# A change to a kernel

A Trainium2 kernel in Tile. Each change is traced through the code before it is run; then its result is given, and at the end why.

## The inputs

From the reference program:

~~~python
D_MODEL = 1024
BATCH = 1
SEQ = 1024
DEPTH = 2
A_WIDTH = D_MODEL // 4
A_GROUPS = 4
A_KERNEL = 31
B_HEADS = 4
B_HEAD_DIM = D_MODEL // 16
B_WIDTH = B_HEADS * 2 * B_HEAD_DIM
C_WIDTH = D_MODEL // 4
C_HEADS = 4
C_HEAD_DIM = C_WIDTH // C_HEADS
CHUNK = 128
MIX_WIDTH = A_WIDTH + B_WIDTH + C_WIDTH
IN_WIDTH = 2 * A_WIDTH + 3 * B_WIDTH + 2 * C_WIDTH
FFN_DIM = ((8 * D_MODEL // 3 + 127) // 128) * 128
FFN_KERNEL = 3
ROPE_THETA = 10000.0
ATTN_BLOCK = 128
LN_EPS = 1e-5
DEEPNORM_ALPHA = (2 * DEPTH) ** 0.25
DEEPNORM_BETA = (8 * DEPTH) ** -0.25
kernel_name = "hybrid_conv_diffattn_gmlp_deepnorm"
_first_inputs = setup_inputs
_narrow_inputs = setup_inputs
~~~

The reference program's inputs, by name, type and shape:

~~~text
x: float32 [1, 1024, 1024]
c: float32 [1, 1024]
positions: int32 [1, 1024]
w_ada: float32 [2, 1024, 6144]
b_ada: float32 [2, 6144]
w_in: float32 [2, 1024, 2560]
b_in: float32 [2, 2560]
conv_a_w: float32 [2, 31, 256]
conv_a_b: float32 [2, 256]
gn_a_g: float32 [2, 256]
gn_a_b: float32 [2, 256]
lam_p: float32 [2, 4, 64]
subln_g: float32 [2, 128]
ln_c_g: float32 [2, 256]
ln_c_b: float32 [2, 256]
w_sp: float32 [2, 4, 128, 128]
b_sp: float32 [2, 4, 128]
w_out: float32 [2, 1024, 1024]
b_out: float32 [2, 1024]
w_up: float32 [2, 1024, 5632]
b_up: float32 [2, 5632]
conv_f_w: float32 [2, 3, 5632]
conv_f_b: float32 [2, 5632]
w_down: float32 [2, 2816, 1024]
b_down: float32 [2, 1024]
ln_g: float32 [2, 2, 1024]
ln_b: float32 [2, 2, 1024]
~~~

## The kernel

This version passes the check below. Parts that the changes do not touch are left out, as marked.

~~~python
import math
from collections import deque
from itertools import chain
from contextlib import ExitStack, nullcontext
import numpy as np
import concourse.bass as bass
import concourse.tile as tile
from concourse import mybir
from concourse.masks import make_identity
F32 = mybir.dt.float32
F32R = mybir.dt.float32r
BF16 = mybir.dt.bfloat16
# ... lines 13 to 15 left out
AX = mybir.AxisListType
P = 128
D = 1024
S = 1024
L = 2
KT = D // P
NT = S // P
FF = 2816
NF = FF // P
EPS = 1e-5
ALPHA = (2 * L) ** 0.25
NEG = -1.0e30
KA = (0, 1, 6, 7)
# ... lines 29 to 37 left out
ZT = {"a": 0, "g": 2, "q": 4, "k": 8}
class Trunk:
    def __init__(self, ctx, tc, a):
        self.tc, self.nc, self.a = tc, tc.nc, a
        self.bufs = {"Xa": 2, "Xb": 2, "Xc": 4, "Ya": 8, "Yb": 4, "Yc": 4, "Ra": 4, "Rb": 4, "tmp": 4, "raw": 3, "rows": 3}
        self.pages = ctx.enter_context(tc.tile_pool(name="pages", bufs=1))
        self.const = ctx.enter_context(tc.tile_pool(name="const", bufs=1))
        self.small = ctx.enter_context(tc.tile_pool(name="small", bufs=2))
# ... lines 46 to 49 left out
        self.bg = deque()
# ... lines 51 to 54 left out
    def page(self, tag, nm, dt=F32, shape=(P, 1024)):
        return self.pages.tile(list(shape), dt, tag=tag, name=self.nm(nm), bufs=self.bufs[tag])
    def psum(self, mm, bank, fill=0):
        if self.ps_ctx:
            self.ps_ctx.close()
        self.ps_ctx = ExitStack()
        self.ps = self.ps_ctx.enter_context(
            self.tc.tile_pool(name=self.nm("ps"), bufs=1, space=bass.MemoryType.PSUM, reuse_waits="tile"))
        self.psb = {"mm": mm, "bank": bank, "fill": fill}
    def mm(self, nm):
        return self.ps.tile([P, 1024], F32, tag="mm", name=self.nm(nm), bufs=self.psb["mm"])
    def bank(self, nm, tag="bank"):
        tag = tag if self.psb[tag] else "bank"
        return self.ps.tile([P, 512], F32, tag=tag, name=self.nm(nm), bufs=self.psb[tag])
    def sm(self, nm, shape, dt=F32, bufs=2):
        return self.small.tile(list(shape), dt, tag=nm, name=self.nm(nm), bufs=bufs)
    def cst(self, nm, shape, dt=F32):
        return self.const.tile(list(shape), dt, tag=nm, name=nm, bufs=1)
# ... lines 73 to 86 left out
    def mix(self, a, b):
        live = [a, b]
        while live:
            for g in list(live):
                try:
                    with self.tc.high_priority(offset=-600 if g is b else 0):
                        next(g)
                    yield
                except StopIteration:
                    live.remove(g)
    def drain_bg(self):
        self.pump(1 << 30)
    def split(self, hi, lo, src, lo_eng=None):
# ... lines 100 to 102 left out
    def mm3(self, ps, lh, ll, rh, rl, first, last):
        mm = self.nc.tensor.matmul
        mm(ps, lh, rh, start=first, stop=False)
        mm(ps, lh, rl, start=False, stop=False)
        mm(ps, ll, rh, start=False, stop=last)
# ... lines 108 to 118 left out
        for _ in range(3):
# ... lines 120 to 123 left out
    def col(self, l, nm, i=0, n=1):
        o = PC[nm] + i
        return self.pc[l][:, o:o + n]
# ... lines 127 to 155 left out
        self.d_k = [d(f"d_k{l}", [4, P, 2, S]) for l in range(L)]
# ... lines 157 to 162 left out
    def lam_cols(self):
# ... lines 164 to 167 left out
        pr = self.page("tmp", "lpr", shape=(P, L, 2, 64))
# ... lines 169 to 216 left out
    def mod_acc(self, l, idx):
        nc = self.nc
        tag, atag = self.mod_cfg
        acc = self.mod_tile[-1] if tag is None else self.page(atag, "macc")
        for k in range(KT):
            raw = self.mod_tile[k % (len(self.mod_tile) - 1)] if tag is None else self.page(tag, "wada")
# ... lines 223 to 230 left out
    def mod_col(self, l, idx, out):
        nc = self.nc
        acc = yield from self.mod_acc(l, idx)
        pb = self.bank("modp", "fill" if self.mod_cfg[0] else "bank")
# ... lines 235 to 256 left out
    def affine_cols(self, l, w):
        nc = self.nc
        sc, sh = self.modc[l, w, "sc"], self.modc[l, w, "sh"]
# ... lines 260 to 267 left out
    def mods(self, l, which):
        for w in (0, 1):
            if (l, w, "sh") not in self.modc:
                for nm in ("sh", "sc"):
                    self.modc[l, w, nm] = self.modc[l - 1, w, nm] if l else self.cst(f"{nm}{w}", [P, 8])
        for idx in which:
            w, kind = divmod(idx, 3)
            if kind == 0:
                yield from self.mod_col(l, idx, self.modc[l, w, "sh"])
            elif kind == 1:
                yield from self.mod_col(l, idx, self.modc[l, w, "sc"])
            else:
                yield from self.mod_row(l, idx, w)
# ... lines 281 to 287 left out
    def to_h(self, rows, H, half, sc, sh, w):
        nc = self.nc
        hi, lo = H
        sl = slice(half * 512, (half + 1) * 512)
# ... lines 292 to 296 left out
    def evac_h(self, pb, H, k, sl, sc, sh, mode):
        nc = self.nc
        hi, lo = H
# ... lines 300 to 324 left out
    def load_win(self, l, m, tag, lo_eng=None):
        nc = self.nc
        raw = self.page("raw", "win")
        nc.sync.dma_start(raw, self.a["w_fm"][l, m])
        hi, lo = self.page(tag, "wh", F32R), self.page(tag, "wl", F32R)
        self.split(hi, lo, raw, lo_eng)
        return hi, lo
    def proj(self, l, m, H, tag, lo_eng=None):
        return self.proj_mm(self.load_win(l, m, tag, lo_eng), H)
    def rotate(self, rot, ps, bias, scale):
        for b in range(4):
            src = slice((b ^ 1) * 32, (b ^ 1) * 32 + 32)
            self.nc.scalar.activation(out=rot[b * 32:b * 32 + 32], in_=ps[src], func=AF.Identity, bias=bias[src],
                                      scale=scale)
    def proj_fill(self, l, m, H, tag, z, bias, scale, rot):
        hi, lo = self.load_win(l, m, tag)
        for half in range(2):
            sl = slice(half * 512, (half + 1) * 512)
            pb = self.bank("prf", "fill")
            for k in range(KT):
                ks = slice(k * P, (k + 1) * P)
# ... lines 346 to 348 left out
    def proj_mm(self, w, H):
        hi, lo = w
        ps = self.mm("prj")
        for half in range(2):
            sl = slice(half * 512, (half + 1) * 512)
            for k in range(KT):
                ks = slice(k * P, (k + 1) * P)
                self.mm3(ps[:, sl], hi[:, ks], lo[:, ks], H[0][k][:, sl], H[1][k][:, sl], k == 0, k == KT - 1)
        return ps
    def conv_taps(self, l, y, acc, c):
        nc = self.nc
        w = lambda j: self.col(l, "caw", c * 31 + j)
        nc.vector.tensor_scalar(out=acc, in0=y, scalar1=w(30), scalar2=self.col(l, "cab", c), op0=ALU.mult, op1=ALU.add)
        yield
        for d in range(1, 31):
            nc.vector.scalar_tensor_tensor(out=acc[:, d:], in0=y[:, :S - d], scalar=w(30 - d), in1=acc[:, d:],
                                           op0=ALU.mult, op1=ALU.add)
            yield
    def group_norm(self, l, acc, O):
# ... lines 368 to 401 left out
        for c in range(2):
            ya = self.page(O + "c", "ya")
            for q in range(2):
# ... lines 405 to 407 left out
                nc.scalar.activation(out=ya[:, q * 512:(q + 1) * 512], in_=pb, func=AF.Silu,
                                     bias=self.col(l, "gnb", c), scale=self.col(l, "gng", c))
                yield
            self.ya.append(ya)
    def proj_tm(self, l, j, H, O, evac):
        nc = self.nc
        wh, wl = [], []
        for i in range(4):
            raw = self.page("raw", "wtm")
            nc.sync.dma_start(raw, self.a["w_tm"][l, j, i])
            hi, lo = self.page(O + "a", "vwh", F32R), self.page(O + "a", "vwl", F32R)
# ... lines 419 to 421 left out
        for tp in range(4):
            ps = self.mm("ptm")
            for tt in range(2):
                t = tp * 2 + tt
                ts_ = slice(t * P, (t + 1) * P)
# ... lines 427 to 446 left out
    def qk_head(self, l, h, H, O, pump, ws=(0, 1), fill=False):
        nc = self.nc
        if h == 0:
            self.trig = [self.page("rows", "trig") for _ in range(2)]
            for i in range(2):
                nc.sync.dma_start(self.trig[i], self.d_trig[i])
            self.qb = self.sm("qb", [P, 4], bufs=1)
            nc.vector.tensor_scalar(out=self.qb, in0=self.col(l, "bin", ZT["q"], 4), scalar1=0.125, scalar2=None,
                                    op0=ALU.mult)
        for w in ws:
            m = (ZT["q"], ZT["k"])[w] + h
            bias, scale = (self.qb[:, h:h + 1], 0.125) if w == 0 else (self.col(l, "bin", m), 1.0)
            rot = self.page("Rb", "rot")
            if fill:
                z = self.page("raw", "z")
                self.proj_fill(l, m, H, O + "b", z, bias, scale, rot)
            else:
                ps = self.proj(l, m, H, O + "b")
                z = self.page("tmp", "z")
                nc.scalar.activation(out=z, in_=ps, func=AF.Identity, bias=bias, scale=scale)
                self.rotate(rot, ps, bias, scale)
            nc.vector.tensor_tensor(out=z, in0=z, in1=self.trig[0], op=ALU.mult)
            nc.vector.tensor_tensor(out=rot, in0=rot, in1=self.trig[1], op=ALU.mult)
            nc.vector.tensor_tensor(out=z, in0=z, in1=rot, op=ALU.add)
            nc.scalar.copy(rot.bitcast(F32R), z)
            nc.vector.tensor_tensor(out=z, in0=z, in1=rot, op=ALU.subtract)
            for x, t in enumerate((rot, z)):
                nc.sync.dma_start((self.d_q, self.d_k)[w][l][h, :, x, :], t)
            self.pump(pump)
# ... lines 476 to 479 left out
        pb = self.bank("wspT")
# ... lines 481 to 489 left out
    def stage_c(self, l, H, O):
# ... lines 491 to 497 left out
        def evac(tp, ps):
# ... lines 499 to 516 left out
            nc.gpsimd.tensor_tensor(out=v, in0=v, in1=gb[:, 0:1, :].to_broadcast([P, 2, 256]), op=ALU.mult)
            nc.gpsimd.tensor_tensor(out=v, in0=v, in1=gb[:, 1:2, :].to_broadcast([P, 2, 256]), op=ALU.add)
            vh, vl = vhl[tp // 2]
            n = slice((tp % 2) * 2, (tp % 2) * 2 + 2)
# ... lines 521 to 524 left out
    def stage_c_tail(self, l, O, whl, uv, vhl):
        nc = self.nc
        yc = [self.page(O + "a", "yc", shape=(P, 4, 256)) for _ in range(2)]
        for h in range(4):
            pb = self.bank("sv")
            hs = slice(h * 64, (h + 1) * 64)
            for q in range(2):
                o = pb[:, q * 256:(q + 1) * 256]
                self.mm3(o, whl[:, 0, h * P:(h + 1) * P], whl[:, 1, h * P:(h + 1) * P], vhl[q][0][:, :, hs],
                         vhl[q][1][:, :, hs], True, True)
            for tp in range(4):
                nc.vector.scalar_tensor_tensor(
                    out=yc[tp // 2][:, (tp % 2) * 2:(tp % 2) * 2 + 2, hs],
                    in0=pb[:, tp * P:(tp + 1) * P].rearrange("p (t e) -> p t e", t=2),
                    scalar=self.col(l, "bsp", h), in1=uv[tp][:, :, hs], op0=ALU.add, op1=ALU.mult)
        self.yc = []
        for c in range(2):
            hi, lo = self.page(O + "a", "ych", F32R), self.page(O + "a", "ycl", F32R)
            for q in range(2):
                pb = self.bank("yct")
                qs = slice(q * 512, (q + 1) * 512)
                for j in range(4):
                    nc.tensor.transpose(pb[:, j * P:(j + 1) * P], yc[q][:, j, c * P:(c + 1) * P], self.ident)
                nc.scalar.copy(hi[:, qs], pb)
                nc.vector.tensor_tensor(out=lo[:, qs], in0=pb, in1=hi[:, qs].bitcast(F32), op=ALU.subtract)
            self.yc.append((hi, lo))
    def glu_gate(self, l, c, psg):
        sig = self.page("tmp", "sig")
        halves = psg if isinstance(psg, list) else [psg]
        n = S // len(halves)
        for i, p in enumerate(halves):
            self.nc.scalar.activation(out=sig[:, i * n:(i + 1) * n], in_=p, func=AF.Sigmoid,
                                      bias=self.col(l, "bin", ZT["g"] + c))
        return sig
    def glu(self, l, c, sig, psa, O):
        y = self.page(O + "c", "convy")
        self.nc.vector.scalar_tensor_tensor(out=y, in0=psa, scalar=self.col(l, "bin", ZT["a"] + c), in1=sig,
                                            op0=ALU.add, op1=ALU.mult)
        self.y.append(y)
        self.acc.append(self.page(O + "c", "convacc"))
    def za_first(self, l, O):
        return [self.load_win(l, ZT[z], O + "b", self.nc.vector) for z in "ga"]
    def stage1(self, l, H, O, pre):
        nc = self.nc
        self.y, self.acc = [], []
        ps = pre if l == 0 else [self.proj_mm(w, H) for w in pre]
        self.glu(l, 0, self.glu_gate(l, 0, ps[0]), ps[1], O)
        self.pump(4)
        sig = self.glu_gate(l, 1, ps[2] if l == 0 else self.proj(l, ZT["g"] + 1, H, O + "b", nc.vector))
# ... lines 574 to 580 stand in the diff
        self.glu(l, 1, sig, self.proj(l, ZT["a"] + 1, H, O + "b", nc.vector), O)
        self.bg.append(self.conv_taps(l, self.y[1], self.acc[1], 1))
        cst = self.stage_c(l, H, O)
        self.qk_head(l, 0, H, O, 15)
        self.stage_c_tail(l, O, *cst)
        self.drain_bg()
        gn = self.group_norm(l, self.acc, O)
        grow = self.gate_row(l, 0)
        self.woA = []
        for h in range(1, 3):
            for w in range(2):
                if h == 1:
                    self.woA.append(self.scaled_wout(l, KA[len(self.woA)], grow, self.page(O + "a", "wout")))
                self.qk_head(l, h, H, O, 0, (w,))
                for _ in range(5):
                    next(gn, None)
            if h == 1:
                stk = self.load_stacks(l, 0)
        for _ in gn:
            pass
# ... lines 601 to 613 stand in the diff
            hi, lo = self.page(O + "a", "yah", F32R), self.page(O + "a", "yal", F32R)
            self.split(hi, lo, self.ya[c])
            self.lhsA.append((hi, lo))
        self.lhsA += self.yc
    def scaled_wout(self, l, k, grow, raw):
        self.nc.sync.dma_start(raw, self.a["w_out"][l, k * P:(k + 1) * P, :])
        self.nc.gpsimd.tensor_tensor(out=raw, in0=raw, in1=grow, op=ALU.mult)
        return raw
    def load_wout(self, l, k, O, grow, raw):
        return self.split_wout(O, self.scaled_wout(l, k, grow, raw))
    def split_wout(self, O, raw):
        nc = self.nc
        hi, lo = self.page(O + "b", "woh", F32R), self.page(O + "c", "wol", F32R)
        self.split(hi, lo, raw)
        return hi, lo
    def gab(self, l, g, i):
        return self.d_gab[l, g, i * KT:(i + 1) * KT].rearrange("k p -> (k p)").partition_broadcast(P)
    def gate_row(self, l, g):
        row = self.page("rows", "grow")
        self.nc.sync.dma_start(row, self.gab(l, g, 0))
        return row
    def load_stacks(self, l, h, X=None):
        nc = self.nc
        if X is None:
            stk = []
            for tag, d in (("Ra", self.d_q), ("Rb", self.d_k)):
                for x in range(2):
                    t = self.page(tag, "stk", F32R)
                    nc.sync.dma_start(t.bitcast(F32), d[l][h, :, x, :])
                    stk.append(t)
            return stk
        q = self.page(X + "b", "stq", F32R, (P, 2, 1024))
        nc.sync.dma_start(q.bitcast(F32), self.d_q[l][h])
        k = self.page(X + "a", "stk", F32R, (P, 2, 1024))
        nc.sync.dma_start(k.bitcast(F32), self.d_k[l][h])
        return [q[:, 0], q[:, 1], k[:, 0], k[:, 1]]
    def load_vp(self, l, h):
        v = self.page("raw", "vp", shape=(P, NT, P))
        self.nc.sync.dma_start(v, self.d_v[l][h])
        return v
    def score(self, ps, stk, i):
        nc = self.nc
        w = (i + 1) * P
        isl = slice(i * P, (i + 1) * P)
        qh, ql, kh, kl = stk
        for c0 in range(0, w, 512):
            c1 = min(w, c0 + 512)
            for n, (q, k) in enumerate(((qh, kh), (ql, kh), (qh, kl))):
                for m in range(2):
                    ms = slice(m * 64, m * 64 + 64)
# ... lines 664 to 722 stand in the diff
            self.lhsB.append((self.page(O + "a", "ybh", F32R), self.page(O + "a", "ybL", F32R)))
        if h >= 2:
            hi, lo = self.lhsB[h - 2]
        for half in halves:
            hs = slice(half * 512, (half + 1) * 512)
            pb = self.bank("obt")
            for i in range(4):
                nc.tensor.transpose(pb[:, i * P:(i + 1) * P], ot[:, half * 4 + i, :], self.ident)
            nc.scalar.activation(out=(yb if h < 2 else hi)[:, hs], in_=pb, func=AF.Identity, scale=self.subs[l])
            if h >= 2:
                nc.vector.scalar_tensor_tensor(out=lo[:, hs], in0=pb, scalar=self.subs[l], in1=hi[:, hs].bitcast(F32),
                                               op0=ALU.mult, op1=ALU.subtract)
        if h < 2:
            nc.sync.dma_start(self.d_yb[l][h], yb)
    def load_yb(self, l, h, O):
        raw = self.page(O + "a", "ybr")
        self.nc.sync.dma_start(raw, self.d_yb[l][h])
# ... lines 740 to 792 stand in the diff
            self.nc.sync.dma_start(x, self.d_xb[t])
        else:
            self.nc.sync.dma_start(x, self.a["x"][0, t * P:(t + 1) * P, :])
            self.nc.gpsimd.tensor_tensor(out=x, in0=x, in1=ab, op=ALU.add)
        return x
    def out_group(self, lhs, w, r, after=None, tiles=range(NT), new=False):
        nc = self.nc
        for t in tiles:
            ts_ = slice(t * P, (t + 1) * P)
            ps = self.mm("og")
            for n in range(2):
                ns = slice(n * 512, (n + 1) * 512)
                for k in range(len(lhs)):
                    self.mm3(ps[:, ns], lhs[k][0][:, ts_], lhs[k][1][:, ts_], w[k][0][:, ns], w[k][1][:, ns], k == 0,
                             k == len(lhs) - 1)
            if new:
                nc.scalar.copy(r[t], ps)
            else:
# ... lines 811 to 839 stand in the diff
        nl, nw = (l, 1) if w == 0 else (l + 1, 0)
        sc, sh = self.modc[nl, nw, "sc"], self.modc[nl, nw, "sh"]
        def after(t):
            self.ln_rows(r[t], w == 0 and t >= 4)
            if w == 0:
                nc.sync.dma_start(self.d_r[l][t], r[t])
            if t % 4 == 3:
                if w:
                    self.to_h(r, H, t // 4, sc, sh, w)
                else:
                    (self.comb_late if t < 4 else self.comb_early)(r, H, sc, sh)
        self.out_group(lhs, wts, r, after, (4, 5, 6, 7, 0, 1, 2, 3) if w == 0 else range(NT))
        return H
    def parts(self, tag, n, dt=F32R):
        out = []
        for _ in range(4 // n):
            t = self.page(tag, "comb", dt, (P, n, 512))
            out += [t[:, i] for i in range(n)]
        return out
    def alloc_comb(self, X, Y):
        H = {}
        for n in ("B22", "T3"):
            t = self.page(X + "a", "comb", F32R, (P, 8, 512))
            H[n] = [[t[:, i] for i in range(4)], [t[:, i] for i in range(4, 8)]]
        low = [self.parts(X + "b", 4) for _ in range(2)]
        H["B11"] = [self.parts(X + "c", 2), self.parts(X + "c", 2)]
        H["B21"] = [self.parts(Y + "a", 2), self.parts(Y + "a", 2)]
        H["T1"] = [self.parts(Y + "a", 2), low[0]]
        H["T2"] = [self.parts(Y + "a", 2), low[1]]
        H["f12"] = self.parts(Y + "b", 2, F32)
        H["T4"] = [self.parts(Y + "b", 2), self.parts(Y + "b", 2)]
        return H
    def comb_in(self, r, half, q, sc, sh, out):
        pb = self.bank("tr")
        for j in range(4):
            self.nc.tensor.transpose(pb[:, j * P:(j + 1) * P], r[half * 4 + j][:, q * P:(q + 1) * P], self.ident)
        self.nc.scalar.activation(out=out, in_=pb, func=AF.Identity, scale=sc[:, q:q + 1], bias=sh[:, q:q + 1])
    def comb_split(self, o, k, src, eng):
        self.nc.scalar.copy(o[0][k], src)
        eng.tensor_tensor(out=o[1][k], in0=src, in1=o[0][k].bitcast(F32), op=ALU.subtract)
    def comb_early(self, r, H, sc, sh):
        nc = self.nc
        H["f3"] = self.parts("tmp", 2, F32)
        H["f22"] = self.parts("tmp", 2, F32)
        for k in range(4):
            self.comb_in(r, 1, k + 4, sc, sh, H["f22"][k])
        for k in range(4):
            self.comb_in(r, 1, k, sc, sh, H["f12"][k])
    def comb_late(self, r, H, sc, sh):
        nc = self.nc
        f = self.parts("Rb", 2, F32) + self.parts("Rb", 2, F32)
# ... lines 891 to 895 left out
        for q in range(4):
            self.comb_in(r, 0, q, sc, sh, f[q])
# ... lines 898 to 915 left out
    def residual(self, l, r, tag):
        nc = self.nc
        ag, ab = self.page(tag, "ag"), self.page(tag, "ab")
# ... lines 919 to 954 left out
        self.ffw, self.ffcc, self.ffcorr = w, cc, corr
    def load_up(self, l, f, g, v):
        self.nc.sync.dma_start(g, self.a["w_up_t"][l, f])
        self.nc.sync.dma_start(v, self.a["w_up_t"][l, NF + f])
        half = lambda t: (t[:, 0:512], t[:, 512:1024])
# ... lines 960 to 965 left out
    def up_first(self, l, c):
        nc = self.nc
        self.up_w = {}
        a11, a12, a21, a22 = self.load_up(l, 0, self.page("raw", "wug"), self.page("raw", "wuv"))
        s = self.page("raw", "wus")
        s1, s2 = s[:, 0:512], s[:, 512:1024]
        tt = nc.vector.tensor_tensor
        tt(out=s1, in0=a21, in1=a22, op=ALU.add)
        tt(out=s2, in0=s1, in1=a11, op=ALU.subtract)
        self.usplit(2, a12, "rows")
        tt(out=a12, in0=a12, in1=s2, op=ALU.subtract)
        self.usplit(3, a12, c)
        self.usplit(1, a11, c)
        self.usplit(5, s1, "rows")
        self.usplit(6, s2, c)
        tt(out=a21, in0=a11, in1=a21, op=ALU.subtract)
        self.usplit(7, a21, c)
        self.up_a22 = a22
    def product(self, ps, H, n, more=False):
        w = self.up_w[n]
        hi, lo = H[{1: "B11", 2: "B21", 3: "B22", 4: "T4", 5: "T1", 6: "T2", 7: "T3"}[n]]
        mm = self.nc.tensor.matmul
        for k in range(4):
            ks = slice(k * P, (k + 1) * P)
# ... lines 990 to 992 left out
    def up_phase(self, l, H, A):
# ... lines 994 to 1002 left out
        raws = [self.page("raw", "wu") for _ in range(3)] + [self.page("tmp", "wu")]
        mods = iter(())
        if l == 0:
            self.mod_cfg = (None, None)
            self.mod_tile = wa + [self.page("rows", "macc")]
            later = self.mods(1, (1, 0, 2, 3, 4, 5))
            mods = chain(self.mods(0, (5,)), later)
# ... lines 1010 to 1028 left out
        for f in range(NF + 1):
            run, nxt = f < NF, f + 1 < NF
# ... lines 1031 to 1120 left out
    def load_act(self, l, f, hi, lo):
        raw = self.page("Ra" if f < 2 else "tmp", "actr")
# ... lines 1123 to 1125 left out
    def load_wdown(self, l, f, hi, lo, grow):
        nc = self.nc
        raw = self.page("raw", "wdn")
# ... lines 1129 to 1132 left out
    def ffn(self, l, H, A, O):
# ... lines 1134 to 1136 left out
        with self.tc.manual_schedule(engines={nc.tensor.engine, nc.scalar.engine, nc.vector.engine}):
            self.up_phase(l, H, A)
        self.psum(3, 2)
        pages = lambda tag, n: [self.page(tag, "dn", F32R) for _ in range(n)]
        ya, xc = pages(A + "a", 8), pages(O + "c", 4)
        xa = []
        for _ in range(2):
# ... lines 1144 to 1147 left out
        for _ in range(2):
# ... lines 1149 to 1151 left out
        grow = self.gate_row(l, 1)
# ... lines 1153 to 1155 left out
        for j, n in enumerate(sizes):
            last = j == len(sizes) - 1
            acts, wts = (xb, xc) if j == 0 else sets[j % 2]
            lhs = [self.load_act(l, f0 + i, acts[2 * i], acts[2 * i + 1]) for i in range(n)]
# ... lines 1160 to 1172 left out
            else:
                self.drain_bg()
                if l + 1 < L:
                    for ww in range(2):
                        self.affine_cols(l + 1, ww)
                    pre = self.za_first(l + 1, A)
# ... lines 1179 to 1182 left out
    def start(self, H, O):
        nc, a = self.nc, self.a
        hi, lo = H
        sc, sh = self.modc[0, 0, "sc"], self.modc[0, 0, "sh"]
        ws = [None] * 3
        ps = [self.mm("za") for _ in range(2)]
# ... lines 1189 to 1194 left out
        def stage_in(k):
            x = self.page("Ra", "xk", shape=(P, NT, P))
            wa = [self.page(tag, "wada0", shape=(P, 4, 2, P)) for tag in (O + "b", "rows")]
# ... lines 1198 to 1200 left out
            if k == 0:
                for i, m in enumerate((ZT["g"], ZT["a"], ZT["g"] + 1)):
                    ws[i] = self.load_win(0, m, O + "a", nc.vector if i == 1 else None)
            acc = self.page("raw" if k else "Rb", "macc0", shape=(P, P))
            for j in range(KT):
                cj, wj = self.cact[:, j:j + 1], wa[j // 4][:, j % 4]
                nc.tensor.matmul(pm[:, 2 * k:2 * k + 1], wj[:, 0], cj, start=False, stop=j == KT - 1,
                                 skip_group_check=True)
                if j == 0:
                    nc.vector.tensor_scalar(out=acc, in0=wj[:, 1], scalar1=cj, scalar2=None, op0=ALU.mult)
                else:
                    nc.vector.scalar_tensor_tensor(out=acc, in0=wj[:, 1], scalar=cj, in1=acc, op0=ALU.mult, op1=ALU.add)
            nc.tensor.matmul(pm[:, 2 * k + 1:2 * k + 2], acc, self.ones, start=False, stop=True, skip_group_check=True)
            for i, out in enumerate((sh, sc)):
                self.mark = nc.vector.tensor_scalar(out=out[:, k:k + 1], in0=pm[:, 2 * k + i:2 * k + i + 1],
                                                    scalar1=self.col(0, "bada", i * 8 + k), scalar2=float(i),
                                                    op0=ALU.add, op1=ALU.add)
            for half in range(2):
                pb = self.bank("tr")
                for j in range(4):
                    nc.tensor.transpose(pb[:, j * P:(j + 1) * P], x[:, half * 4 + j, :], self.ident)
                self.evac_h(pb, H, k, slice(half * 512, (half + 1) * 512), sc, sh, "ad")
        def za(k):
            for i in range(3):
                for half in range(2):
                    sl = slice(half * 512, (half + 1) * 512)
                    ks = slice(k * P, (k + 1) * P)
                    self.mm3(ps[i][:, sl] if i < 2 else pz[half], ws[i][0][:, ks], ws[i][1][:, ks], hi[k][:, sl],
                             lo[k][:, sl], k == 0, k == KT - 1)
        stage_in(0)
        for k in range(KT):
            if k + 1 < KT:
                stage_in(k + 1)
            za(k)
            if k >= 3:
                with self.tc.high_priority(offset=-200):
                    for _ in range(3):
                        next(rope, None)
        for _ in rope:
            pass
        return ps + [pz]
    def run(self):
        self.modc = {}
        self.mod_cfg = ("Ra", "Rb")
        self.psum(2, 3, 1)
        self.setup()
        for _ in self.mods(0, ()):
            pass
        X, Y = "X", "Y"
        H = self.alloc_h(X)
        pre = self.start(H, Y)
        for l in range(L):
            self.l = l
# ... lines 1254 to 1261 stand in the diff
                H, pre = nxt
        self.ps_ctx.close()
_INS = ("x", "positions", "c_t", "pcol", "prow", "rope_c", "w_ada", "w_fm", "w_tm", "lam_p", "w_sp", "w_out",
        "w_up_t", "w_down", "ln_g", "ln_b", "w_ada0", "x_k")
def _layout(inp):
    f = {k: np.asarray(v) for k, v in inp.items()}
    cols = lambda v: v.reshape(v.shape[:-1] + (v.shape[-1] // P, P)).swapaxes(-1, -2)
    pcol = []
    for l in range(L):
        caw = f["conv_a_w"][l].reshape(31, 2, P).transpose(2, 1, 0).reshape(P, 62)
        bada = cols(f["b_ada"][l])
        bi = f["b_in"][l]
        binc = np.concatenate([cols(bi[:1536]), cols(bi[1536:])], axis=1)
        cfw = f["conv_f_w"][l].reshape(3, 44, P).transpose(2, 0, 1).reshape(P, 132)
        lncol = lambda v: v.reshape(2, 8, P).transpose(2, 0, 1).reshape(P, 16)
        parts = [bada, binc, caw, cols(f["conv_a_b"][l]), cols(f["gn_a_g"][l]), cols(f["gn_a_b"][l]),
                 cols(f["subln_g"][l]), f["b_sp"][l].T, cols(f["b_up"][l]), cfw, cols(f["conv_f_b"][l]),
                 lncol(f["ln_g"][l]), lncol(f["ln_b"][l]), cols(f["b_out"][l]), cols(f["b_down"][l])]
        pcol.append(np.concatenate(parts, axis=1))
    w_in = f["w_in"]
    fm = w_in[:, :, :1536].reshape(L, KT, P, 12, P).transpose(0, 3, 2, 1, 4).reshape(L, 12, P, 1024)
    tm = w_in[:, :, 1536:].reshape(L, 4, 2, P, 2, 512).transpose(0, 4, 1, 3, 2, 5).reshape(L, 2, 4, P, 1024)
    up = f["w_up"].reshape(L, KT, P, 44, P).transpose(0, 3, 2, 1, 4).reshape(L, 44, P, 1024)
    prow = np.concatenate([f["b_in"][:, 1536:2560], f["ln_c_g"], f["ln_c_b"]], axis=1)
    half = np.arange(P) % 32
# ... lines 1287 to 1289 left out
    out.update(c_t=f["c"][0].reshape(KT, P).T, pcol=np.stack(pcol), prow=prow, rope_c=np.stack([inv[half], sign], axis=1),
               w_fm=fm, w_tm=tm, w_up_t=up,
               w_ada0=f["w_ada"][0, :, :2 * D].reshape(KT, P, 2, KT, P).transpose(3, 1, 0, 2, 4),
               x_k=f["x"][0].reshape(NT, P, KT, P).transpose(2, 1, 0, 3))
# ... lines 1294 to 1297 left out
def kernel(**inputs):
    import concourse.bacc as bacc
    from concourse.bass_utils import run_bass_kernel_spmd
    nc = bacc.Bacc("TRN2", target_bir_lowering=False, num_devices=1)
    arrays, aps = {}, {}
    for name, v in _layout(inputs).items():
        arrays[f"in_{name}"] = v
        aps[name] = nc.dram_tensor(f"in_{name}", v.shape, mybir.dt.from_np(v.dtype), kind="ExternalInput").ap()
# ... lines 1306 to 1310 left out
~~~

## The check

Each version is built for the chip and then run in the instruction-level simulator with its race detector on. The run must end, and the outputs must be finite and agree with the reference within bounds. A version can fail by a data race, a semaphore race, a deadlock, NaN or inf, wrong values, a read of memory that it has not written, or a refusal by the build. The simulator fills memory that was never written with NaN and refuses most reads of bytes that still belong to an earlier tile. Tile gives a tile its slot at its first write; tiles of one tag take their slots in the order in which the code first writes them, while other ready work may be reordered; a deadlock over slots is found when the kernel is built.

## Change 1, to the kernel above

~~~diff
--- before.py
+++ after.py
@@ -574,7 +574,7 @@
         self.drain_bg()
         if l == 0:
             self.mod_cfg = ("Rb", "Rb")
-            self.bg.append(self.mix(self.mods(0, (2, 4)), self.conv_taps(l, self.y[0], self.acc[0], 0)))
+            self.bg.append(self.mix(self.mods(0, (2,)), self.conv_taps(l, self.y[0], self.acc[0], 0)))
         else:
             self.bg.append(self.conv_taps(l, self.y[0], self.acc[0], 0))
         self.stage_v(l, H, O)
@@ -601,13 +601,14 @@
         self.lhs_a(O)
         vp = self.load_vp(l, 0)
         self.lhsB, self.lhs0, self.wB = [], [], []
-        self.at = O + "c"
-        att = self.attention(l, self.X, O, stk, vp, grow)
         self.qk_head(l, 3, H, O, 0, (0,))
-        next(att)
-        self.qk_head(l, 3, H, O, 0, (1,), True)
-        self.at = self.X + "c"
-        return att, grow
+        wk = self.load_win(l, ZT["k"] + 3, O + "b")
+        self.wA = []
+        with self.tc.manual_schedule(engines={nc.tensor.engine, nc.scalar.engine, nc.vector.engine}):
+            r = self.attention(l, H, self.X, O, stk, vp, grow, wk)
+        self.psum(3, 2)
+        self.up_first(l, O + "c")
+        return r, self.lhsB, self.wB[2:]
     def lhs_a(self, O):
         self.lhsA = []
         for c in range(2):
@@ -664,59 +665,79 @@
                     nc.tensor.matmul(ps[m][:, c0:c1], q[ms, isl], k[ms, c0:c1], start=n == 0, stop=n == 2 and c1 != w)
         for m in range(2):
             nc.tensor.matmul(ps[m][:, i * P:w], self.identb, self.maskb, start=False, stop=True)
-    def attn_unit(self, l, at, stk, vp, i, ot, ss):
-        nc = self.nc
-        w = (i + 1) * P
-        small = i < 4
-        sums = self.sm("sums", [P, 2], bufs=4)
-        mx = self.sm("mx", [P, 2], bufs=4)
-        if small:
-            ps2 = self.mm("sc")
+    def att_max(self, u):
+        nc = self.nc
+        w, ps = u["w"], u["ps"]
+        mx = u["mx"] = self.sm("mx", [P, 2], bufs=4)
+        if u["small"]:
+            nc.vector.tensor_reduce(out=mx, in_=u["ps2"].rearrange("p (m k) -> p m k", m=2)[:, :, :w], axis=AX.X,
+                                    op=ALU.max, negate=True)
+        else:
+            for m in range(2):
+                nc.vector.tensor_reduce(out=mx[:, m:m + 1], in_=ps[m][:, :w], axis=AX.X, op=ALU.max, negate=True)
+    def att_score(self, u, stk):
+        u["w"] = (u["i"] + 1) * P
+        u["small"] = u["i"] < 4
+        if u["small"]:
+            ps2 = u["ps2"] = self.mm("sc")
+            u["ps"] = [ps2[:, 0:512], ps2[:, 512:1024]]
+        else:
+            u["ps"] = [self.mm("sc"), self.mm("sc")]
+        self.score(u["ps"], stk, u["i"])
+    def att_exp(self, u):
+        nc = self.nc
+        w = u["w"]
+        if u["small"]:
             p2 = self.page("tmp", "p")
-            ps = [ps2[:, 0:512], ps2[:, 512:1024]]
-            pr = [p2[:, 0:512], p2[:, 512:1024]]
+            pr = u["p"] = [p2[:, 0:512], p2[:, 512:1024]]
         else:
-            ps = [self.mm("sc"), self.mm("sc")]
-            pr = [self.page("tmp", "p") for _ in range(2)]
-        self.score(ps, stk, i)
+            pr = u["p"] = [self.page("tmp", "p") for _ in range(2)]
+        sums = u["sums"] = self.sm("sums", [P, 2], bufs=4)
         for m in range(2):
-            if not small:
-                nc.vector.tensor_reduce(out=mx[:, m:m + 1], in_=ps[m][:, :w], axis=AX.X, op=ALU.max, negate=True)
-        if small:
-            nc.vector.tensor_reduce(out=mx, in_=ps2.rearrange("p (m k) -> p m k", m=2)[:, :, :w], axis=AX.X,
-                                    op=ALU.max, negate=True)
-        for m in range(2):
-            nc.scalar.activation(out=pr[m][:, :w], in_=ps[m][:, :w], func=AF.Exp, bias=mx[:, m:m + 1],
+            nc.scalar.activation(out=pr[m][:, :w], in_=u["ps"][m][:, :w], func=AF.Exp, bias=u["mx"][:, m:m + 1],
                                  accum_out=sums[:, m:m + 1])
-        rc = self.sm("rc", [P, 2], bufs=4)
+    def att_diff(self, l, u):
+        nc = self.nc
+        w, sums = u["w"], u["sums"]
+        rc = u["rc"] = self.sm("rc", [P, 2], bufs=4)
         nc.vector.reciprocal(out=rc, in_=sums)
         rho = self.sm("rho", [P, 1], bufs=4)
         nc.vector.tensor_scalar(out=rho, in0=rc[:, 1:2], scalar1=sums[:, 0:1], scalar2=self.nlam[l], op0=ALU.mult,
                                 op1=ALU.mult)
-        ad = pr[0]
-        self.unit_end = nc.vector.scalar_tensor_tensor(out=ad[:, :w], in0=pr[1][:, :w], scalar=rho, in1=ad[:, :w],
-                                       op0=ALU.mult, op1=ALU.add)
-        a = self.page(at, "at")
+        ad = u["p"][0]
+        nc.vector.scalar_tensor_tensor(out=ad[:, :w], in0=u["p"][1][:, :w], scalar=rho, in1=ad[:, :w], op0=ALU.mult,
+                                       op1=ALU.add)
+    def att_turn(self, u, at):
+        nc = self.nc
+        i, ad = u["i"], u["p"][0]
+        a = u["a"] = self.page(at, "at")
         for b0 in range(0, i + 1, 4):
             b1 = min(i + 1, b0 + 4)
             pb = self.bank("at")
             for j in range(b0, b1):
                 nc.tensor.transpose(pb[:, (j - b0) * P:(j - b0 + 1) * P], ad[:, j * P:(j + 1) * P], self.ident)
             nc.scalar.copy(a[:, b0 * P:b1 * P], pb[:, :(b1 - b0) * P])
+    def att_out(self, u):
+        nc = self.nc
+        i, vp, a = u["i"], u["vp"], u["a"]
         po = self.bank("pv")
         for j in range(i + 1):
             nc.tensor.matmul(po[:, 0:P], a[:, j * P:(j + 1) * P], vp[:, j, :], start=j == 0, stop=j == i)
-        o = ot[:, i, :]
-        nc.scalar.activation(out=o, in_=po[:, 0:P], func=AF.Identity, scale=rc[:, 0:1])
-        nc.scalar.activation(out=po[:, 256:384], in_=o, func=AF.Square, accum_out=ss[:, i:i + 1])
-    def head_end(self, l, h, O, ot, ss, halves=(0, 1)):
+        o = u["ot"][:, i, :]
+        nc.scalar.activation(out=o, in_=po[:, 0:P], func=AF.Identity, scale=u["rc"][:, 0:1])
+        nc.scalar.activation(out=po[:, 256:384], in_=o, func=AF.Square, accum_out=u["ss"][:, i:i + 1])
+    def head_norm(self, ot, ss, halves):
         nc = self.nc
         cs = slice(halves[0] * 4, halves[-1] * 4 + 4)
         nc.vector.tensor_scalar(out=ss[:, cs], in0=ss[:, cs], scalar1=1.0 / P, scalar2=None, op0=ALU.mult)
         self.rsqrt(ss[:, cs], ss[:, cs])
+    def head_scale(self, ot, ss, halves):
+        cs = slice(halves[0] * 4, halves[-1] * 4 + 4)
         o = ot[:, cs]
-        nc.vector.tensor_tensor(out=o, in0=o, in1=ss[:, cs].unsqueeze(2).to_broadcast([P, 4 * len(halves), P]),
-                                op=ALU.mult)
+        self.nc.vector.tensor_tensor(out=o, in0=o, in1=ss[:, cs].unsqueeze(2).to_broadcast([P, 4 * len(halves), P]),
+                                     op=ALU.mult)
+    def head_turn(self, l, h, O, ot, halves):
+        nc = self.nc
         if h < 2:
             yb = self.page("tmp", "yb")
         elif len(self.lhsB) < h - 1:
@@ -740,53 +761,140 @@
         hi, lo = self.page(O + "a", "ybh", F32R), self.page(O + "a", "ybL", F32R)
         self.split(hi, lo, raw)
         return hi, lo
-    def attention(self, l, H, O, stk, vp, grow):
-        pend = None
-        for h in range(4):
-            ot = self.page("rows", "ot", shape=(P, NT, P))
-            ss = self.sm("oss", [P, NT])
-            for n, i in enumerate((7, 6, 3, 5, 2, 4, 1, 0) if h < 3 else (7, 6, 5, 4, 0, 1, 2, 3)):
-                self.attn_unit(l, self.at, stk, vp, i, ot, ss)
-                if n == 1 and pend:
-                    self.head_end(*pend)
-                if h >= 1 and l == 0:
-                    if n == 0 and h == 1:
-                        self.mod_cfg = (None, None)
-                        mt = self.page(H + "a", "wada", shape=(P, 4, 1024))
-                        self.mod_tile = [mt[:, i] for i in range(4)]
-                        late = self.mods(0, (3,))
-                    with self.tc.issue_after(self.unit_end.ins):
-                        next(late, None)
-                if n == (1 if h else 4) and h + 1 < 4:
-                    nxt = self.load_stacks(l, h + 1, H)
-                    nvp = self.load_vp(l, h + 1)
-                k = {(2, 3): 0, (2, 5): 1, (2, 7): 2, (3, 0): 3}.get((h, n))
-                if k is not None:
-                    if k < 2:
-                        self.lhs0.append(self.load_yb(l, k, O))
-                    self.wB.append(self.load_wout(l, 2 + k, O, grow, self.page(O + "a", "wout")))
-                if h == 3 and n == 4:
-                    self.head_end(l, h, O, ot, ss, (1,))
-                yield
-            pend = (l, h, O, ot, ss)
-            stk, vp = nxt, nvp
-        self.head_end(*pend, (0,))
+    def key_chunks(self, l, h, H, w):
+        nc = self.nc
+        m = ZT["k"] + h
+        hi, lo = w
+        bias = self.col(l, "bin", m)
+        z, rot = self.page("raw", "z"), self.page("Rb", "rot")
+        for half in range(2):
+            sl = slice(half * 512, (half + 1) * 512)
+            pb = self.bank("prf", "fill")
+            for k in range(KT):
+                ks = slice(k * P, (k + 1) * P)
+                self.mm3(pb, hi[:, ks], lo[:, ks], H[0][k][:, sl], H[1][k][:, sl], k == 0, k == KT - 1)
+                if k == 3:
+                    yield
+            nc.scalar.activation(out=z[:, sl], in_=pb, func=AF.Identity, bias=bias)
+            self.rotate(rot[:, sl], pb, bias, 1.0)
+            yield
+        nc.vector.tensor_tensor(out=z, in0=z, in1=self.trig[0], op=ALU.mult)
+        nc.vector.tensor_tensor(out=rot, in0=rot, in1=self.trig[1], op=ALU.mult)
+        yield
+        nc.vector.tensor_tensor(out=z, in0=z, in1=rot, op=ALU.add)
+        nc.scalar.copy(rot.bitcast(F32R), z)
+        nc.vector.tensor_tensor(out=z, in0=z, in1=rot, op=ALU.subtract)
+        for x, t in enumerate((rot, z)):
+            nc.sync.dma_start(self.d_k[l][h, :, x, :], t)
+        yield
+    def fill_chunks(self, lhs, w, r, tiles, scale=1.0):
+        for t in tiles:
+            yield from self.out_fill_steps(lhs, w, r, t, scale)
+    def attention(self, l, H, X, O, stk, vp, grow, wk):
+        nc = self.nc
+        r = {}
+        order = (4, 5, 0, 1, 2, 3, 6, 7)
+        keys = self.key_chunks(l, 3, H, wk)
+        fillA = self.fill_chunks(self.lhsA, self.wA, r, order, 1.0 if l else ALPHA)
+        fill0 = self.fill_chunks(self.lhs0, self.wB, r, order)
+        raws = ab = pend = None
+        late = iter(())
+        def finish(u):
+            self.att_diff(l, u)
+        units = [(h, n, i) for h in range(4)
+                 for n, i in enumerate((7, 6, 3, 5, 2, 4, 1, 0) if h < 3 else (7, 6, 5, 4, 0, 1, 2, 3))]
+        prev = None
+        heads = {}
+        for g, (h, n, i) in enumerate(units):
+            if n == 0:
+                heads[h] = (self.page("rows" if h else "raw", "ot", shape=(P, NT, P)), self.sm("oss", [P, NT]))
+                if h:
+                    stk, vp = nxt, nvp
+            ot, ss = heads[h]
+            u = {"i": i, "vp": vp, "ot": ot, "ss": ss}
+            self.att_score(u, stk)
+            if prev:
+                self.att_diff(l, prev)
+            self.att_max(u)
+            if prev:
+                self.att_turn(prev, (O if g < 6 else X) + "c")
+            self.att_exp(u)
+            fills = keys if g < 6 else fillA if g < 24 else fill0
+            if g >= 8 or g < 6:
+                next(fills, None)
+            if prev:
+                self.att_out(prev)
+            if g >= 24:
+                next(fills, None)
+            if h and n == 1:
+                self.head_norm(*heads[h - 1], (0, 1))
+            if h and n == 2:
+                self.head_scale(*heads[h - 1], (0, 1))
+                self.head_turn(l, h - 1, O, heads[h - 1][0], (0, 1))
+            if h == 3 and n == 5:
+                self.head_norm(ot, ss, (1,))
+            if h == 3 and n == 6:
+                self.head_scale(ot, ss, (1,))
+                self.head_turn(l, h, O, ot, (1,))
+            if g == 4:
+                if l == 0:
+                    ab = self.page("rows", "ab")
+                    nc.sync.dma_start(ab, self.gab(0, 0, 1))
+                raws = self.page(X + "a", "wout", shape=(P, 4, 1024))
+                for k in range(len(self.woA), 4):
+                    self.woA.append(self.scaled_wout(l, KA[k], grow, raws[:, k - 2]))
+            if 4 <= g < 8:
+                self.wA.append(self.split_wout(O, self.woA[g - 4]))
+            if h == 0:
+                t = order[n]
+                r[t] = self.load_res(t, ab) if n >= 5 else None
+                if n == 5:
+                    for t in order[:5]:
+                        r[t] = self.load_res(t, ab)
+            if h == 1 and n == 0 and l == 0:
+                self.mod_cfg = (None, None)
+                mt = self.page(X + "a", "wada", shape=(P, 4, 1024))
+                self.mod_tile = [mt[:, j] for j in range(4)]
+                late = self.mods(0, (3, 4))
+            if n == (1 if h else 6) and h + 1 < 4:
+                nxt = self.load_stacks(l, h + 1, X)
+                nvp = self.load_vp(l, h + 1)
+            k = {(2, 3): 0, (2, 5): 1, (2, 7): 2, (3, 0): 3}.get((h, n))
+            if k is not None:
+                if k < 2:
+                    self.lhs0.append(self.load_yb(l, k, O))
+                self.wB.append(self.load_wout(l, 2 + k, O, grow, self.page(O + "a", "wout")))
+            next(late, None)
+            prev = u
+        self.att_diff(l, prev)
+        self.att_turn(prev, X + "c")
+        next(fill0, None)
+        self.att_out(prev)
+        self.head_norm(ot, ss, (0,))
+        for _ in fillA:
+            pass
+        for _ in fill0:
+            pass
+        self.head_scale(ot, ss, (0,))
+        self.head_turn(l, 3, O, ot, (0,))
         if l == 0:
             for _ in late:
                 pass
             self.affine_cols(0, 1)
-    def out_fill(self, lhs, w, r, tiles, scale=1.0):
-        nc = self.nc
-        for t in tiles:
-            ts_ = slice(t * P, (t + 1) * P)
-            for n in range(2):
-                ns = slice(n * 512, (n + 1) * 512)
-                pb = self.bank("of", "fill")
-                for k in range(len(lhs)):
-                    self.mm3(pb, lhs[k][0][:, ts_], lhs[k][1][:, ts_], w[k][0][:, ns], w[k][1][:, ns], k == 0,
-                             k == len(lhs) - 1)
-                nc.vector.scalar_tensor_tensor(out=r[t][:, ns], in0=r[t][:, ns], scalar=scale, in1=pb, op0=ALU.mult,
-                                               op1=ALU.add)
+        return r
+    def out_fill_steps(self, lhs, w, r, t, scale):
+        nc = self.nc
+        ts_ = slice(t * P, (t + 1) * P)
+        lhs = lhs[:4]
+        for n in range(2):
+            ns = slice(n * 512, (n + 1) * 512)
+            pb = self.bank("of", "fill")
+            for k in range(len(lhs)):
+                self.mm3(pb, lhs[k][0][:, ts_], lhs[k][1][:, ts_], w[k][0][:, ns], w[k][1][:, ns], k == 0,
+                         k == len(lhs) - 1)
+            nc.vector.scalar_tensor_tensor(out=r[t][:, ns], in0=r[t][:, ns], scalar=scale, in1=pb, op0=ALU.mult,
+                                           op1=ALU.add)
+            yield
     def load_res(self, t, ab):
         x = self.page("Ra" if t < 4 else "Rb", "r")
         if ab is None:
@@ -811,29 +919,6 @@
                 nc.vector.tensor_tensor(out=r[t], in0=ps, in1=r[t], op=ALU.add)
             if after:
                 after(t)
-    def stage3(self, l, H, O, att):
-        nc = self.nc
-        att, grow = att
-        raws = self.page(H + "a", "wout", shape=(P, 4, 1024))
-        for i in range(4 - len(self.woA)):
-            self.woA.append(self.scaled_wout(l, KA[len(self.woA)], grow, raws[:, i]))
-        wA = [self.split_wout(O, raw) for raw in self.woA]
-        ab = None
-        if l == 0:
-            ab = self.page("rows", "ab")
-            nc.sync.dma_start(ab, self.gab(0, 0, 1))
-        order = (4, 5, 0, 1, 2, 3, 6, 7)
-        r = {}
-        for t in order:
-            next(att)
-            r[t] = self.load_res(t, ab)
-        for _ in att:
-            pass
-        self.out_fill(self.lhsA, wA, r, order, 1.0 if l else ALPHA)
-        self.out_fill(self.lhs0, self.wB[:2], r, order)
-        self.psum(3, 2)
-        self.up_first(l, O + "c")
-        return r, self.lhsB, self.wB[2:]
     def boundary(self, l, w, lhs, wts, r, X):
         nc = self.nc
         H = self.alloc_h(X) if w else self.alloc_comb(X, "Y" if X == "X" else "X")
@@ -1254,8 +1339,7 @@
             if l:
                 self.psum(2, 3, 1)
             self.X = X
-            att = self.stage1(l, H, Y, pre)
-            r, lhsB, wB = self.stage3(l, X, Y, att)
+            r, lhsB, wB = self.stage1(l, H, Y, pre)
             H2 = self.boundary(l, 0, lhsB, wB, r, X)
             nxt = self.ffn(l, H2, Y, X)
             if nxt:
~~~

### Trace

1. The hunks, in order.
 - stage1: the background gate work drops index 4, leaving `self.mods(0, (2,))`.
 - stage1 end: `wk = self.load_win(...)` (tag Yb), `self.wA`, and a `manual_schedule` over tensor, scalar and vector around `attention`; then `psum(3, 2)` and `up_first`.
 - `attn_unit` is cut into `att_score`, `att_max`, `att_exp`, `att_diff`, `att_turn`, `att_out` (tags mm, tmp, bank, small, Yc/Xc).
 - `head_end` becomes `head_norm`, `head_scale`, `head_turn`.
 - `key_chunks` (raw, Rb, fill bank), `fill_chunks`, `out_fill_steps` (fill bank) and the new `attention` (rows, raw, Xa, Xb, Ra, Rb, Ya, Yb, Yc).
 - `stage3` is removed; `run` calls `stage1` directly.

2. Generator counts. `key_chunks` yields at `k == 3` and at the end of each half (4), once after the trig products, once after the DMAs: 6. It is stepped at g = 0..5, so the `d_k` write for head 3 is emitted at g=5; head 3's stacks load at h=2, n=1 (g=17). `fillA` yields 8 tiles × 2 = 16 and is stepped at g = 8..23. `fill0` is stepped twice in each of g = 24..31, also 16; later calls find it spent. Every product is issued once.

3. Operands of the fills. `woA` holds two pages from h==1; at g=4 `range(len(self.woA), 4)` adds k=2,3 into `raws[:, 0]` and `raws[:, 1]`. `wA` grows at g=4..7, and `fillA` first runs at g=8 with four entries. `lhsA` is two ya pairs plus two yc pairs, so `lhs[:4]` cuts nothing. `fill0` starts at g=24; `lhs0` got entries at g=19 and g=21, and `wB[0]`, `wB[1]` the same. `len(lhs)` is then 2, so the stop flag lands on k=1 and `wB[2:]` goes on to the boundary.

4. Is a residual read while it is None? `r[t] = ... if n >= 5 else None` puts None at n=0..4, and n=5 loads tiles 3, 4, 5, 0, 1, 2; n=6 and 7 load 6 and 7. First use is g=8. The scale is `1.0 if l else ALPHA` for A and 1.0 for the second group, as in the removed `stage3`.

5. Ra and Rb, four slots each. Head 0's stacks hold two of each until g=7's score. In Rb the key rot is first written at g=1 and its DMA is emitted at g=5, before the loads of that unit; r4 and r5 take the two non-stack slots, r6 and r7 wait for g=7's score. Those waits sit on DMAs and Pool, which are outside the manual set, and the score needs neither. In Ra, r3 and r0 fit and r1, r2 wait likewise. No cycle.

6. Tag rows, three slots: trig, trig, grow. Trig is last read by the keys step of g=4, which is emitted before `ab` is taken. Head 1's `ot` takes the other trig slot. Head 2's takes `ab`'s, whose last reader is r7's add. Head 3's, first written at g=25, takes head 1's slot, whose transposes were issued at g=18. Closed by putting head 0's `ot` in raw.

7. Tag raw, three slots: vp0, the key z (g=0 to 5), `ot` of head 0 (first written in `att_out` at g=1). The window pages are released by their splits. vp1 at g=6 takes z's slot; vp2 at g=9 takes vp0's, whose last reader is `att_out(prev)` at g=8; vp3 at g=17 takes that of head 0's `ot`, last read at g=10. `u["vp"]` keeps the right tile for a unit that finishes in the next head.

8. Xa, two slots. H is read until the keys' matmuls at g=3; `raws` comes at g=4 and `at` moves to Xc at g=6. The wada tile at g=8 follows `raws`, split by g=7. k1's stack (g=6) holds the other until g=15's score; k2 then takes it before g=16, k3 after g=23. PE stalls at the head change, but its earlier work does not need the new stack.

9. PSUM. `psum(2, 3, 1)` is 2×2 + 3 + 1 = 8 banks. Large units use both mm slots; `att_score(u)` waits only for the previous unit's max and exp, already issued. The fill bank is used by keys until g=3 and by the fills from g=8, each group closed and evacuated by ACT or DVE before the next. In `modp` `mod_cfg[0]` is None, so it uses "bank". The Trainium skill's PSUM page makes the first matmul of a group clear the bits of its whole bank; `start=k == 0` groups own their bank alone. In `att_out` the square goes to `po[:, 256:384]` of the same bank by the engine that read it, after the chain has stopped.

10. tmp, four slots: two units at most use two pages each, and the previous unit's pages end in `att_turn` before `att_exp`. `yb` at h=1, n=2 comes in a unit with i=3, which uses one page; with two more at the next unit that is four.

11. Software pipelining. `u["rc"]` is made in `att_diff(prev)` before `att_out(prev)`. At n=0 of a head the previous head's last unit finishes in `att_out(prev)`, and `head_norm` runs at n=1, later. For head 3, half 1 holds units 7, 6, 5, 4 at n=0..3; the last is out at n=4, before the norm at n=5. Half 0 ends after the loop, with `att_out(prev)` ahead of `head_norm(ot, ss, (0,))`. The name `finish` is never called.

12. Yb, Yc and Ya. q3's window and `wk` fill Yb; four woh pages follow at g=4..7, once `wk` ends at g=3. Yc: `at` tiles through g=5 are interleaved with wol 0 and 1 and each ends within its unit. Then wA holds all of Yb and Yc, and lhsA all eight of Ya, until fillA's last matmul at g=23. At g=19 `load_yb` and `load_wout` ask for new pages of these tags. Does that close a cycle? It does if a manual engine holds that first write: ACT at g=19 would wait for PE at g=23, which waits for ACT's copy of `a` at g=20. If the writers are DMA and Pool, they wait aside and only fill0 at g=24 depends on them.

13. The engine that writes `hi` stands in `split`, whose lines 100 to 102 are left out. The printed lines give `lo_eng` an override to vector, nothing about `hi`. `scaled_wout` is on Pool, and `load_yb`'s fetch is on sync. The same holds for the second yah pair: ych/ycl (4), wout (2) and the first yah/yal (2) fill Ya, so it waits for the wout pages released by the splits of g=4 and 5; it was issued before the manual region and is needed only at g=8. The printed lines neither close nor prove a deadlock.

14. Modulation order. Index 2 is still drained before `gate_row(l, 0)`. Indices 3 and 4 are stepped from g=8, exhausted by `for _ in late`, and `affine_cols(0, 1)` comes after, so the boundary reads finished columns. Layer 1 takes its columns from `later` in `up_phase`, untouched.

15. Weighing. Counts, names, data and the PSUM, raw, rows, Ra/Rb and Xa slots close. The riskiest access is the first write of woh and ybh at g=19 while lhsA and wA hold every slot until g=23; it closes if `split` stays off the ordered engines, and otherwise ends as a deadlock at build. The careful placement elsewhere (`ot` in raw, loads deferred to n=5, `at` moved at g=6) agrees with the slot counts. With no fault proven on the printed lines, the forecast is a pass, with deadlock the main alternative.

Verdict before the run: it passes the check (chance of passing: 56 in 100).

### Result

The version deadlocked.

~~~text
DeadlockException: Deadlock detected!
Tile ffcc_1856_13183 (needed by I-13188, InstTensorTensor from kernel.py::1035) is waiting for a slot of tag 'ffcc' of pool 'small' (bufs=1); all of that tag's slots are held by ffcc_821_4556.
Tile ffcorr_1857_13184 (needed by I-13187, InstTensorTensor from kernel.py::1034) is waiting for a slot of tag 'ffcorr' of pool 'small' (bufs=1); all of that tag's slots are held by ffcorr_822_4557.
Tile ybr_550_3343 (needed by I-3344, InstDMACopy from kernel.py::760) is waiting for a slot of tag 'Ya' of pool 'pages' (bufs=8); all of that tag's slots are held by yah_272_2071, yah_274_2075, yal_273_2072, yal_275_2076, ych_207_1597, ych_211_1613, ycl_208_1598, ycl_212_1614.
Tile stk_522_3207 (needed by I-3208, InstDMACopy from kernel.py::649) is waiting for a slot of tag 'Xa' of pool 'pages' (bufs=2); all of that tag's slots are held by stk_421_2721, wada_406_2646.
Tile wuv_731_4132 (needed by I-4134, InstDMACopy from kernel.py::1043) is waiting for a slot of tag 'raw' of pool 'pages' (bufs=3); all of that tag's slots are held by vp_422_2723, vp_523_3209, wug_730_4131.
If the tiles on a line above must be live at the same time, raise bufs= for their tag or give some of them another tag.
  line 1391, in kernel: with tile.TileContext(nc, schedule_with_timeline_sim=True) as tc:
~~~

## Trying a fix

Step 12's cycle is real: ybr_550_3343 is g=19's `load_yb`, and the eight Ya holders, yah_272_2071 through ych_211_1613 and ycl_212_1614, are lhsA. `split` likely writes `hi` on ACT. Every yb/wB split must follow fillA's g=23 step, while lhs0's pair precedes fill0.

~~~diff
--- before.py
+++ after.py
@@ -860,6 +860,5 @@
                 nxt = self.load_stacks(l, h + 1, X)
                 nvp = self.load_vp(l, h + 1)
-            k = {(2, 3): 0, (2, 5): 1, (2, 7): 2, (3, 0): 3}.get((h, n))
-            if k is not None:
+            for k in {23: (0, 1), 24: (2,), 25: (3,)}.get(g, ()):
                 if k < 2:
                     self.lhs0.append(self.load_yb(l, k, O))
~~~

The g=23 splits now follow fillA's sixteenth step, so an ordered engine waits only for work already issued. Two loads take exactly eight Ya pages; wout 2 and 3 reuse split raws, and the four lhsB pages join four of lhs0. Four wB pairs fit Yb and Yc. `fill0` finds both entries at g=24, and `grow` lives one unit longer without holding up `ot`. A second fault after g=19 or in layer 1 remains possible, but no such cycle appears in the printed lines. Chance of passing: 82 in 100.

The patched version passed the check.

The run confirms the order of loads in the simulator, not on a chip; moving `k` 2 and 3 was not tested alone. The patch cures the fault. It gives up the staggered placing of the loads from g=19. Raising `Ya` alone would leave woh and wol waiting. "must follow fillA's g=23 step" is stricter than the rule: a split may stand ahead of that step if the step depends on nothing from the split onward in the order of the split's own engine. The engine in `split` was a guess, since its lines are left out; the deadlock and the patched run together show only that some write of `split` stands on an ordered engine.

## Why change 1 failed

A tile takes its slot at its first write, as "The check" states, and an engine in a manual order cannot pass an instruction that waits for one. So the slot's last reader may not depend on anything later in that engine's order. The kernel before change 1 also had the load at (2, 3), but no manual order over attention, so other ready work could be reordered.

On a chip. The build stops while the instructions are being ordered, so no program exists and nothing reaches a chip.

The trace in hindsight. Step 12 drew the right cycle. Step 13 then set it aside with "The printed lines neither close nor prove a deadlock", and step 15 leaned on "careful placement elsewhere". The assumption left unchecked was that `split` might avoid the ordered engines.

Printed code weighed against that. `comb_split` does `self.nc.scalar.copy(o[0][k], src)` and gives `eng` only to the second half. `stage_c_tail` writes `hi` with `nc.scalar.copy`. `split` likewise has only `lo_eng` to vary. Only a `split` wholly off the ordered engines would escape, so deadlock deserved more than even weight.

Step 13 noted that the fetch is on sync, and step 15 named the first write of woh and ybh. The message stops one step earlier, at that fetch: being outside the manual order does not help when a `split` on an ordered engine waits for it. The patched version passed with only the loads moved.

To carry over. When a change puts engines under a fixed order, take each new tile's first use on those engines and ask whether the last reader of the slot it needs depends on anything from that use onward in the order. A load that merely waited under free reordering can close a cycle.
